# A change to a kernel

A Trainium2 kernel in raw Bass. Each change is traced through the code before it is run; then its result is given, and at the end why.

## The inputs

From the reference program:

~~~python
D_MODEL = 1024
BATCH = 1
SEQ = 1024
DEPTH = 1
PLE_DIM = 256
D_CONF = D_MODEL // 2
D_SC = D_MODEL // 2
N_GROUPS_CONF = 8
N_GROUPS_SC = 8
CONF_KERNEL = 31
SC_KERNEL = 3
FFN_KERNEL = 3
D_FF = 2816
EPS = 1e-6
W_IN_COLS = 2 * D_CONF + 3 * D_SC + 2 * D_MODEL
GRID_W = 64
CTX_LEN = 256
D_MIX = D_MODEL
D_ATTN = D_MIX // 2
D_POOL = D_MIX - D_ATTN
MLA_HEADS = 4
QK_NOPE_DIM = 128
QK_ROPE_DIM = 64
QK_HEAD_DIM = QK_NOPE_DIM + QK_ROPE_DIM
V_HEAD_DIM = D_ATTN // MLA_HEADS
Q_LORA_RANK = 256
KV_LORA_RANK = 128
ROPE_AXIS_DIM = QK_ROPE_DIM // 2
ROPE_BASE = 10000.0
POOL_WINDOWS = (2, 4, 8, 16)
POOL_GROUPS = len(POOL_WINDOWS)
POOL_GROUP_DIM = D_POOL // POOL_GROUPS
Q_BLOCK = 128
NORM_EPS = 1e-6
OFF_CQ = 0
OFF_CKV = OFF_CQ + Q_LORA_RANK
OFF_KR = OFF_CKV + KV_LORA_RANK
OFF_GA = OFF_KR + QK_ROPE_DIM
OFF_PIN = OFF_GA + D_ATTN
OFF_GP = OFF_PIN + D_POOL
D_IN_PROJ = OFF_GP + D_POOL
_drawn_inputs = setup_inputs
def setup_inputs(seed=0):
    out = dict(first_inputs(seed))
    for name, value in second_inputs(seed + 1).items():
        if name != "x":
            out[name + "_2"] = value
    return out
def setup_inputs(seed=0):
    import zlib
    import numpy as np
    out = dict(_drawn_inputs(seed))
    spreads = {}
    factors = {'b_gate': 8.0,
     'conv_a_b': 4.79,
     'ln_a_g': 3.21,
     'ln_a_b': 8.0,
     'conv_f_b': 6.214,
     'g_ple': 7.987,
     'ctx_2': 8.0,
     'c_ctx_2': 8.0,
     'b_mod_2': 5.488,
     'norm_g_2': 3.107,
     'q_lora_g_2': 8.0,
     'w_uq_2': 4.478,
     'kv_lora_g_2': 8.0,
     'q_norm_g_2': 8.0,
     'k_norm_g_2': 8.0,
     'pool_scale_2': 4.412}
    for name, (base, spread) in spreads.items():
        noise = np.random.default_rng([zlib.crc32(name.encode()), seed]).standard_normal(out[name].shape)
        drawn = base * np.exp(spread * noise) if base else spread * noise
        out[name] = __import__('jax').numpy.asarray(drawn.astype(out[name].dtype))
    for name, factor in factors.items():
        out[name] = (out[name] * factor).astype(out[name].dtype)
    return out
~~~

## The kernel

This version passes the check below. Parts that the changes do not touch are left out, as marked.

~~~python
import concourse.bass as bass
from concourse import mybir
from contextlib import ExitStack
F32 = mybir.dt.float32
F32R = mybir.dt.float32r
ALU = mybir.AluOpType
ACT = mybir.ActivationFunctionType
AX = mybir.AxisListType
P = 128
S = 1024
D = 1024
KD = D // P
# ... lines 13 to 21 left out
CTX = 256
NKEY = S + CTX
KT = NKEY // P
HEADS, NOPE, ROPE, VD = 4, 128, 64, 128
QH = NOPE + ROPE
# ... lines 27 to 32 stand in the diff
    [("conv_a_w", 124), ("conv_a_b", 4)],
    [("b_gate", 16), ("ln_a_g", 4), ("ln_a_b", 4), ("conv_b_w", 12), ("g_ffn", 8), ("conv_f_b", 22),
     ("g_ple", 8), ("g_final", 8), ("norm_g_2", 8), ("b_mod_2", 24), ("q_lora_g_2", 2),
# ... lines 36 to 38 left out
COL = {}
for _b, _bin in enumerate(ROWS):
# ... lines 41 to 44 left out
SLABS = {}
_at = 0
for _name, _n in (("glu", 2 * KC), ("short", 3 * KC), ("mix_b", 2 * KD), ("mix_a", 2 * KD), ("wo", KD),
                  ("ffn", 4), ("ffn_loop", 6 * (NCH - 1)), ("ffn_end", 2), ("w_ple", 2), ("ple", KD), ("ga", 4), ("mla_in", 4),
                  ("pin", 4), ("w_pool", 2), ("pool", 4), ("heads", HEADS), ("out", KD), ("end", 0)):
    SLABS[_name] = _at
    _at += _n
JOBS = {}
_at = 0
for _name, _n in (("x", 8), ("glu", 2 * KC), ("short", 3 * KC), ("mix_b", 2 * KD), ("mix_a", 2 * KD), ("wo", KD),
                  ("ffn", 4), ("ctx", 2), ("p", 2), ("ffn_loop", 12 * (NCH - 1)), ("ffn_end", 8),
                  ("ple", 2 * KD), ("ga", 4), ("mla_in", 6), ("pin", 4), ("pool", 8), ("heads", 0),
                  ("out", KD), ("end", 0)):
    JOBS[_name] = _at
    _at += _n
class Lin:
    def __init__(self, c, n=0, i=0):
        self.c, self.n, self.i = c, n, i
    def __add__(self, k):
        return Lin(self.c + k, self.n, self.i)
    def val(self, k=0):
        return self.c + k + self.n * self.i if self.n else self.c + k
    def half(self):
        return self.c // 2 + (self.n // 2) * self.i if self.n else self.c // 2
    @property
    def slot(self):
        assert self.n % 2 == 0
        return self.c % 2
# ... lines 73 to 75 left out
def build_program(nc, A, out, ydram):
    KB4 = 4096
    TB = 4160
    def at(name, shape, dtype, offset):
        return nc.alloc_sbuf_tensor_at(name, shape, dtype, offset=offset)
# ... lines 81 to 85 left out
    o_xbh = o_xal + 8 * KB4
    o_xbl = o_xbh + 8 * KB4
    o_r = o_xbl + 8 * KB4
    o_c = o_r + 8 * KB4
    o_t = o_c + 3648
    o_rbc = o_t + 4 * TB
# ... lines 92 to 95 left out
    XAh = at("xa_hi", [P, 8, S], F32R, o_xah)
    XAl = at("xa_lo", [P, 8, S], F32R, o_xal)
    XBh = at("xb_hi", [P, 8, S], F32R, o_xbh)
    XBl = at("xb_lo", [P, 8, S], F32R, o_xbl)
# ... lines 100 to 111 left out
    xs = at("x_scaled", [P, 2, D], F32, o_r + 3 * KB4)
    sqj = [at(f"sq_junk{k}", [P, D], F32, o_r + (5 + 2 * k) * KB4) for k in range(2)]
    rows = at("rows", [P, 3, P], F32, o_r + 6 * KB4)
    LPAD = TAPS_A - 1
    gpad = at("glu_pad", [P, KC, S + LPAD + 2], F32, o_r)
    conv = at("conv_a", [P, KC, S], F32, o_xbl)
    modw = at("w_mod", [P, 2, H], F32, o_xah + 6 * KB4)
    modw0 = [at(f"w_mod_first{k}", [P, 4, H], F32, o) for k, o in enumerate((o_xah + 2 * KB4, o_xal + 2 * KB4))]
    modacc = at("mod_acc", [P, 2, H], F32, o_xah + 7 * KB4)
    xcols = [at("x_columns_0", [P, 4, S], F32, o_xbl + 4 * KB4), at("x_columns_1", [P, 4, S], F32, o_xbh + 4 * KB4)]
# ... lines 122 to 132 left out
    wpoolh = at("w_pool_hi", [P, 4, P], F32R, o_t + 15360)
    wpooll = at("w_pool_lo", [P, 4, P], F32R, o_t + 15360 + 2048)
    ga = at("silu_gate_a", [P, HEADS, S], F32, o_xal)
    cosb = at("cosb", [ROPE, S], F32, o_xah)
# ... lines 137 to 147 stand in the diff
    U3 = at("u3", [P, NKEY], F32, o_t + 15360)
    upad = at("u_pad", [P, TB // 4], F32, o_xah)
    wA = at("win_a", [P, TB // 4], F32, o_xah + TB)
# ... lines 151 to 157 stand in the diff
    KNh = at("kn_hi", [P, NKEY], F32R, o_xbh + 12288)
    KNl = at("kn_lo", [P, NKEY], F32R, o_xbh + 17408)
    KRs = at("kr_hi_hi", [P, NKEY], F32R, o_xbh + 22528)
    KRl = at("kr_lo_lo", [P, NKEY], F32R, o_xbh + 27648)
    Vh = at("v_hi", [P, KT, 2 * VD], F32R, o_xbh + 32768)
# ... lines 163 to 169 stand in the diff
    Pr = [at(f"prob{k}", [P, NKEY], F32, o_t + KT * 2 * P * 4 + 5120 * k) for k in range(2)]
    ybuf = at("y_back", [P, 8, S], F32, o_xbh)
    yout = at("out_t", [P, 2, S], F32, o_xbl)
# ... lines 173 to 176 left out
    def sem(name):
        if name not in sems:
            sems[name] = nc.alloc_semaphore(name)
        return sems[name]
    def pair(job, a=0, b=1024, p=P):
        return PS[0:p, 1024 * job.slot + a:1024 * job.slot + b]
    def x_pair(job):
        return PS[:, ST + 1024 * job.slot:ST + 1024 * (job.slot + 1)]
    def f32(ap):
        return ap.bitcast(F32)
# ... lines 187 to 195 left out
    pair_free = [sem("pair_free0"), sem("pair_free1")]
    job_done, split_done, slab_begun = sem("job_done"), sem("split_done"), sem("slab_begun")
    def free(job):
        return pair_free[job.slot], job.half() + 1
    def settle(engine):
        engine.wait_ge(sem("consts_in"), 48)
    def sync_program(sp):
        def load(slab, dst_cols, src, first=False):
            if not first:
                sp.wait_ge(split_done, slab.val(-1))
            sp.dma_start(dst_cols, src).then_inc(raw_in[slab.slot], 16)
        def slab8(slab, w, c, first=False):
            load(slab, raw[:, slab.slot, :].rearrange("p (k n) -> p k n", n=P),
                 w[:, ds(c, P)].rearrange("(k p) n -> p k n", p=P), first)
# ... lines 210 to 213 left out
        L = Lin(SLABS["glu"])
        def x_rows(t, n, arrived):
            sp.dma_start(xn[:, t:t + n, :], A["x"][0, t * P:(t + n) * P, :].rearrange("(t p) f -> p t f", p=P)).then_inc(sem(arrived), 16)
        x_rows(0, 1, "x_in0")
        sp.dma_start(gbc[:, :], A["g_mix"][0:1, :].to_broadcast([P, D])).then_inc(sem("consts_in"), 16)
# ... lines 219 to 221 left out
        sp.wait_ge(sem("xs_ready"), 1)
        x_rows(4, 2, "x_in0")
        slab8(L + 1, w_in, 0, True)
        sp.wait_ge(sem("xs_ready"), 2)
# ... lines 226 to 235 left out
        def x_columns(u, m):
            to = xcols[u][:, m, :] if isinstance(m, int) else xcols[u][:, ds(m), :].rearrange("p o n -> p (o n)")
            sp.dma_start(to.rearrange("p (t f) -> p t f", f=P),
                         A["x"][0, :, ds(m * P + u * 4 * P, P)].rearrange("(t p) f -> p t f", p=P)).then_inc(sem(f"x_in{u}"), 16)
        for name, c, w2, a, b, off in (("mix_b", 3584, A["w_b_out"][0], 0, 3, 5), ("mix_b", 3584, A["w_b_out"][0], 3, 8, -3),
                                       ("mix_a", 2560, A["w_a_out"][0], 0, 2, 0), ("mix_a", 2560, A["w_a_out"][0], 2, 6, 0),
                                       ("mix_a", 2560, A["w_a_out"][0], 6, 8, 0)):
            if (name, a) == ("mix_a", 2):
                sp.wait_ge(job_done, JOBS["mix_a"])
# ... lines 245 to 261 left out
        sp.wait_ge(job_done, JOBS["ffn"])
        sp.dma_start(cstage[:, :, :], A["ctx_2"][0].rearrange("(t p) f -> p t f", p=P)).then_inc(sem("ctx_p_in"), 16)
        sp.dma_start(pstage[:, :, :], A["p"][0, 0].rearrange("(t p) f -> p t f", p=P)).then_inc(sem("ctx_p_in"), 16)
# ... lines 265 to 267 left out
        def mod_rows(k, g):
            sp.wait_ge(sem("mod_mac"), g * 16 + (2 * k + 15))
            sp.dma_start(modw[:, k % 2, :], A["w_mod_2"][0][k * P:(k + 1) * P, ds(g * H + H, H)]).then_inc(sem(f"modw_in{k % 2}"), 16)
# ... lines 271 to 279 left out
        L = Lin(SLABS["ffn_end"])
# ... lines 281 to 283 left out
        with sp.Fori(0, KD // 2) as q:
            for u in range(2):
                slab8(Lin(SLABS["ple"] + u, 2, q), A["w_ple_gate"][0], q * (2 * P) + u * P)
        w2 = A["w_in_2"][0]
        L = Lin(SLABS["ga"])
        for i in range(4):
            slab8(L + i, w2, OFF_GA + i * P)
        sp.wait_ge(sem("rf_bc"), 1)
        sp.dma_start(cosb[:, :], A["rope_cos"]).then_inc(sem("rope_in"), 16)
        sp.dma_start(sinb[:, :], A["rope_sin"]).then_inc(sem("rope_in"), 16)
        for m in range(8):
            sp.wait_ge(sem("y_ready"), m + 1)
            sp.dma_start(ydram[m], R[:, m, :]).then_inc(sem("y_out"), 16)
        L = Lin(SLABS["mla_in"])
# ... lines 298 to 311 stand in the diff
            src = raw[:, L.slot, :]
            load(L, src[:, 0:NOPE], w_kv[:, h * 2 * P:h * 2 * P + NOPE])
            q2 = src[:, NOPE:NOPE + 4 * P].rearrange("p (k c) -> p k c", c=2 * P)
            sp.dma_start(q2[:, :, 0:QH],
                         w_q[:, h * QH:(h + 1) * QH].rearrange("(k p) n -> p k n", p=P)).then_inc(sem(f"head_w{h % 2}"), 16)
            pairs = w_q[:, h * QH + NOPE:(h + 1) * QH].rearrange("(k p) (a u j) -> p k a u j", p=P, u=2, j=16)
            for k in range(2):
                swap = q2[:, k, QH:2 * P].rearrange("p (a u j) -> p a u j", u=2, j=16)
                for u in range(2):
                    sp.dma_start(swap[:, :, u, :], pairs[:, k, :, 1 - u, :]).then_inc(sem(f"head_w{h % 2}"), 16)
            if h % 2 == 0:
                sp.dma_start(src[:, 5 * P:7 * P].rearrange("p (g n) -> p g n", n=VD),
                             w_kv[:, h * 2 * P:(h + 2) * 2 * P].rearrange("p (g n) -> p g n", n=2 * P)[:, :, NOPE:NOPE + VD]
# ... lines 325 to 332 stand in the diff
        L = Lin(SLABS["out"])
        slab8(L, A["w_out_2"][0], 0)
        slab8(L + 1, A["w_out_2"][0], P)
        sp.wait_ge(sem("y_out"), 8 * 16)
        sp.wait_ge(sem("pv_done"), 4 * HEADS)
        for m in range(8):
            sp.dma_start(ybuf[:, m, :], ydram[m]).then_inc(sem("y_in"), 16)
        for m in range(2, 8):
            slab8(L + m, A["w_out_2"][0], m * P)
        for m in range(8):
            sp.wait_ge(sem("on_ready"), m + 1)
            sp.dma_start(out[0, :, m * P:(m + 1) * P].rearrange("(t p) f -> p t f", p=P),
                         onat[:, m % 2, :, :]).then_inc(sem(f"out_done{m % 2}"), 16)
        for k in range(2):
            sp.wait_ge(sem(f"out_done{k}"), 4 * 16)
    def pool_program(pool, n_slabs):
        def split(slab, first=False, lag=0, hi=None, lo=None, n=1024):
# ... lines 350 to 355 left out
            if not first:
                pool.wait_ge(slab_begun, slab.val(-lag))
            nc.gpsimd.tensor_tensor(small[:, 30 + slab.slot:31 + slab.slot], ones[:, 0:1], ones[:, 0:1], ALU.mult)
            nc.gpsimd.tensor_scalar(hi, src, 1.0, 0.0, ALU.mult, ALU.add).then_inc(sem("split_hi"), 1)
            pool.wait_ge(sem("split_hi"), slab.val(1))
            nc.gpsimd.tensor_tensor(lo, src, f32(hi), ALU.subtract).then_inc(split_done, 1)
# ... lines 362 to 402 left out
    def tensor_program(pe):
# ... lines 404 to 415 left out
        def gemm(job, slab, rh, rl, kts, wcol, new_slab=True, n=1024, each_k=None, waited=KD, order=None,
                 col0=0, p=P, begins=1, weights=None, between=None):
            if job.n or job.c >= 2:
                pe.wait_ge(pair_free[job.slot], job.half())
            if new_slab:
                pe.wait_ge(split_done, slab.val(1))
            cuts = [(a, min(a + H, n)) for a in range(0, n, H)]
            order = order or range(kts)
            for n_k, k in enumerate(order):
                if between is not None:
                    between(n_k)
                if each_k is not None and k < waited:
                    pe.wait_ge(each_k[0], each_k[1] + (k + 1))
                if weights is None:
                    w = slice(wcol(k), wcol(k) + P)
                    wh, wl = whi[0:p, slab.slot, w], wlo[0:p, slab.slot, w]
                else:
                    wh, wl = (x[0:p, wcol(k)[0], wcol(k)[1]] for x in weights)
                last = split_products(
                    [pair(job, a, b) for a, b in cuts], wh, wl,
                    [rh[0:p, k, col0 + a:col0 + b] for a, b in cuts],
                    [rl[0:p, k, col0 + a:col0 + b] for a, b in cuts],
                    k == order[0], k == order[-1], begins if new_slab and k == order[0] else None)
            last.then_inc(job_done, 1)
        def w8(k):
            return k * P
        def transposes(job, srcs):
            if job.n or job.c >= 2:
                pe.wait_ge(pair_free[job.slot], job.half())
            for j, src in enumerate(srcs):
                last = nc.tensor.transpose(pair(job, j * P, j * P + P), src, ident[:, :])
            last.then_inc(job_done, 1)
# ... lines 448 to 510 left out
        J, L = Lin(JOBS["mix_b"]), Lin(SLABS["mix_b"])
# ... lines 512 to 524 left out
        J, L = Lin(JOBS["mix_a"]), Lin(SLABS["mix_a"])
# ... lines 526 to 531 left out
        for m in range(KD):
# ... lines 533 to 537 left out
            gemm(Lin(JOBS["wo"] + m), Lin(SLABS["wo"] + m), XAh, XAl, KD, w8, each_k=(sem("mx_lo"), 0) if m == 0 else None)
        def ffn_down(J, L, slot, begins=1):
# ... lines 540 to 550 left out
        J, L = Lin(JOBS["ffn"]), Lin(SLABS["ffn"])
# ... lines 552 to 575 left out
        J, L = Lin(JOBS["ffn_end"]), Lin(SLABS["ffn_end"])
# ... lines 577 to 583 left out
        J, L = Lin(JOBS["ple"]), Lin(SLABS["ple"])
        gemm(J, L, XBh, XBl, KD, w8, each_k=(sem("fx_lo"), 8))
# ... lines 586 to 596 left out
        J, L = Lin(JOBS["ga"]), Lin(SLABS["ga"])
        for i in range(4):
            gemm(J + i, L + i, XBh, XBl, KD, w8, each_k=(sem("h_lo"), 0) if i == 0 else None)
        J, L = Lin(JOBS["mla_in"]), Lin(SLABS["mla_in"])
        pe.wait_ge(sem("h_lo"), 9)
        for k in range(2):
            gemm(J + 2 * k, L + k, XBh, XBl, KD, w8)
            gemm(J + (2 * k + 1), L + k, hch, hcl, KD, w8, new_slab=False, n=CTX)
        for k in range(2):
            gemm(J + (4 + k), L + (2 + k), XBh, XBl, KD, w8)
        pe.wait_ge(sem("kr_sb"), 2)
        for a in (0, H):
            last = mm(PS[0:ROPE, ST + a:ST + a + H], rotm[:, :], krT[:, a:a + H], start=True, stop=True)
        last.then_inc(sem("rot_pe"), 1)
        pe.wait_ge(sem("kr_sq"), 2)
        for t in range(KT):
            last = mm(PS[:, SC + 32 + t:SC + 33 + t], sqkr[:, t * P:(t + 1) * P], ones[0:ROPE, 0:1], start=True, stop=True)
        column_sums(sqck, KT, 0, sem("ck_sq"), 2)
        J, L = Lin(JOBS["pin"]), Lin(SLABS["pin"])
        gemm(J, L, XBh, XBl, KD, w8)
        pe.wait_ge(sem("krot_mul"), 1)
        broadcast(dgck[:, :, :], KT, 6)
        column_sums(cqs[:, 0, :], 8, 16, sem("cq_ss"), 1)
# ... lines 620 to 629 stand in the diff
            mm(out, wh, rl, start=False, stop=False)
            return f, mm(out, wl, rh, start=False, stop=final)
        def key_product(h, c):
            w = slice(0, NOPE)
            slot = Lin(SLABS["heads"] + h).slot
            k = slice(H * c, min(H * (c + 1), NKEY))
            first, last = three(PS[:, k], whi[:, slot, w], wlo[:, slot, w], CKh[:, k], CKl[:, k])
# ... lines 637 to 682 left out
        def scores(g, a, k0, k1, sums=None):
# ... lines 684 to 695 left out
            mm(o, QRs[:, q], KRs[:, k], start=False, stop=False)
            if sums is not None:
                query_sum(sums + 3)
            return mm(o, QRs[:, q], KRl[:, k], start=False, stop=True)
        def pv(g):
# ... lines 701 to 709 left out
                mm(o, Vh[:, k, v], PTh[:, k, :], start=k == 0, stop=False)
                mm(o, Vh[:, k, v], PTl[:, k, :], start=False, stop=False)
                last = mm(o, Vl[:, k, v], PTh[:, k, :], start=False, stop=k == KT - 1)
# ... lines 713 to 720 stand in the diff
            pe.wait_ge(split_done, L.val(1))
            if h:
                pe.wait_ge(sem("s_read"), 8 * h)
                turn(before, 0)
            key_product(h, 0).then_inc(sem("kn_pe"), 1)
# ... lines 726 to 731 stand in the diff
            query_product(h, 0, NOPE, 3)
            if h:
                turn(before, 3)
# ... lines 735 to 747 left out
            if h % 2 == 0:
# ... lines 749 to 751 left out
                for i in range(KT // 2):
                    for k in (2 * i, 2 * i + 1):
                        keys = slice(k * P, (k + 1) * P)
                        o = PS[:, H * (2 + i) + 2 * P * (k % 2):H * (2 + i) + 2 * P * (k % 2 + 1)]
                        mm(o, CKh[:, keys], whi[:, L.slot, wv], start=True, stop=False)
# ... lines 757 to 762 left out
            pe.wait_ge(sem("kr_lo"), 2)
# ... lines 764 to 814 left out
        J, L = Lin(JOBS["out"]), Lin(SLABS["out"])
        for m in range(9):
            if m < 8:
                gemm(J + m, L + m, XAh, XAl, KD, w8, each_k=(sem("br_lo"), 0) if m == 0 else None, waited=4,
# ... lines 819 to 827 left out
    def one(f):
        return f[0], 1
# ... lines 830 to 833 left out
    rql, rqs = small[:, 88:96], small[:, 96:104]
# ... lines 835 to 839 left out
    def scalar_program(act):
        fn = nc.scalar.activation
# ... lines 842 to 907 left out
        def gate_sigmoid(name, a, b, c0):
            with act.Fori(a, b) as m:
                J = Lin(JOBS[name], 2, m)
                act.wait_ge(job_done, J.val(1))
                act.wait_ge(pair_free[1], (J + 1).half())
                fn(T[0][:, 0:S], pair(J), ACT.Sigmoid, bias=dcol("b_gate", m + c0)).then_inc(*one(free(J)))
# ... lines 914 to 924 left out
        fn(rbc[:, :], PS[:, ST:ST + S], ACT.Copy).then_inc(sem("rbc_ready"), 1)
        for i in range(4):
            act.wait_ge(sem("ln_n"), i + 1)
            fn(conv[:, i, :], conv[:, i, :], ACT.Silu, scale=col("ln_a_g", i), bias=col("ln_a_b", i)).then_inc(sem("a_silu"), 1)
            act.wait_ge(sem("a_silu"), i + 1)
            fn(XBh[:, i, :], conv[:, i, :], ACT.Copy).then_inc(sem("branch_hi"), 1)
        gate_sigmoid("mix_b", 7, 8, 8 - 3)
        gate_sigmoid("mix_a", 0, 8, 0)
        for m in range(8):
            act.wait_ge(sem("mix_done"), m + 1)
            if m == 0:
                act.wait_ge(job_done, JOBS["wo"])
            fn(XAh[:, m, :], R[:, m, :], ACT.Copy).then_inc(sem("mx_hi"), 1)
        with act.Fori(0, KD // 2) as q:
            for u in range(2):
# ... lines 940 to 943 left out
                fn(T[0][:, 0:S], PS[:, ST:ST + S], ACT.Copy).then_inc(sem("xt_sb"), 1)
                act.wait_ge(pair_free[u], (J + 0).half() + 1)
                fn(tile(XBh, m), tile(R, m), ACT.Copy, scale=dcol("g_ffn", m)).then_inc(sem("fx_hi"), 1)
# ... lines 947 to 960 left out
        fn(rbc[:, :], PS[:, ST:ST + S], ACT.Copy).then_inc(sem("rbc_ready"), 1)
        def ffn_chunk(n, slot):
            for k in range(2):
# ... lines 964 to 966 left out
                fn(XAh[:, 2 * slot + k, :], T[3][:, 0:S], ACT.Copy).then_inc(sem("f_hi"), 1)
        ffn_chunk(0, 0)
        for t in range(2):
            J = Lin(JOBS["ctx"] + t)
            act.wait_ge(job_done, J.val(1))
            fn(ctxT[:, :, t * P:(t + 1) * P], pair(J).rearrange("p (m n) -> p m n", n=P), ACT.Copy).then_inc(*one(free(J)))
        for k in range(2):
            J = Lin(JOBS["p"] + k)
            act.wait_ge(job_done, J.val(1))
            fn(XAh[:, 4 + k, :], pair(J), ACT.Copy).then_inc(sem("pt_hi"), 1)
# ... lines 977 to 981 left out
        for m in range(KD):
            act.wait_ge(*free(Lin(JOBS["ffn_end"] + m)))
            fn(XBh[:, m, :], R[:, m, :], ACT.Copy, scale=col("g_ple", m)).then_inc(sem("fx_hi"), 1)
# ... lines 985 to 990 left out
        fn(rbc[:, :], PS[:, ST:ST + S], ACT.Copy).then_inc(sem("rbc_ready"), 1)
# ... lines 992 to 1002 left out
        fn(rbc[:, :], PS[:, ST:ST + S], ACT.Copy).then_inc(sem("rh_bc"), 1)
        act.wait_ge(sem("bc_pe"), 5)
        fn(T[3][:, 0:S], PS[:, ST:ST + S], ACT.Copy).then_inc(sem("rf_bc"), 1)
        for m in range(8):
# ... lines 1007 to 1011 left out
            fn(XBh[:, m, :], T[2][:, 0:S], ACT.Copy).then_inc(sem("h_hi"), 1)
# ... lines 1013 to 1015 left out
        fn(hch[:, :, :], ctxT[:, :, :], ACT.Copy).then_inc(sem("h_hi"), 1)
        for i in range(4):
            J = Lin(JOBS["ga"] + i)
            act.wait_ge(job_done, J.val(1))
            fn(ga[:, i, :], pair(J), ACT.Silu).then_inc(*one(free(J)))
        J = Lin(JOBS["mla_in"])
        for k, (j, a, b) in enumerate(((J, 0, S), (J + 1, S, NKEY))):
            act.wait_ge(job_done, j.val(1))
            if k == 0:
                act.wait_ge(sem("y_ready"), 8)
            fn(sqck[:, a:b], pair(j, 0, b - a), ACT.Square).then_inc(sem("ck_sq"), 1)
            fn(ckvT[:, a:b], pair(j, 0, b - a), ACT.Copy).then_inc(*one(free(j)))
        for k, (j, a, b) in enumerate(((J + 2, 0, S), (J + 3, S, NKEY))):
            act.wait_ge(job_done, j.val(1))
            fn(sqkr[:, a:b], pair(j, 0, b - a, ROPE), ACT.Square).then_inc(sem("kr_sq"), 1)
            fn(krT[:, a:b], pair(j, 0, b - a, ROPE), ACT.Copy, scale=col("k_norm_g_2", 1, ROPE)).then_inc(sem("kr_sb"), 1)
        for k in range(2):
            j = J + (4 + k)
            act.wait_ge(job_done, j.val(1))
            fn(cqs[:, k, :], pair(j), ACT.Square).then_inc(sem("cq_sq"), 1)
            if k == 0:
                act.wait_ge(sem("y_out"), 8 * 16)
            fn(CQh[:, k, :], pair(j), ACT.Copy, scale=col("q_lora_g_2", k)).then_inc(sem("cq_hi"), 1)
# ... lines 1039 to 1073 stand in the diff
                act.wait_ge(sem("pv_done"), g)
            act.wait_ge(sem("pt_pe"), 6 * g + j + 1)
            o = H * (5 + j % 2)
            fn(PTh[:, k0:k1, P * a:P * (a + 1)], PS[:, o:o + (k1 - k0) * P].rearrange("p (t n) -> p t n", n=P),
               ACT.Copy).then_inc(sem("pt_hi_"), 1)
# ... lines 1079 to 1083 left out
        for h in range(HEADS):
            before = 4 * h - 1
            for c in range(3):
                if h:
                    turned_hi(before, c)
                k = slice(H * c, min(H * (c + 1), NKEY))
                act.wait_ge(sem("kn_pe"), 3 * h + c + 1)
                fn(KNh[:, k], PS[:, k], ACT.Copy, scale=col("k_norm_g_2", 0)).then_inc(sem("kn_hi"), 1)
            for c in range(3):
                k = slice(H * c, min(H * (c + 1), NKEY))
                act.wait_ge(sem("kn_lo"), 3 * h + c + 1)
# ... lines 1095 to 1100 stand in the diff
                turned_hi(before, 4)
            act.wait_ge(sem("nope_pe"), 2 * h + 1)
            fn(QNh[:, 0:H], PS[:, 0:H], ACT.Copy, scale=col("q_norm_g_2", 0)).then_inc(sem("qn_hi"), 1)
            if h:
# ... lines 1105 to 1110 stand in the diff
            fn(QRs[0:ROPE, :], qwork[0:ROPE, :], ACT.Copy).then_inc(sem("qr_hi"), 1)
            act.wait_ge(sem("k_var"), h + 1)
            fn(ksd, kvar, ACT.Sqrt, scale=1.0 / QH, bias=eps_col).then_inc(sem("k_sd"), 1)
            act.wait_ge(sem("qn_lo"), 2 * h + 2)
            fn(sqk[:, H:S], PS[:, H:S], ACT.Square).then_inc(sem("qn_sq"), 1)
            if h % 2 == 0:
                for i in range(KT // 2):
                    act.wait_ge(sem("v_pe"), 5 * (h // 2) + i + 1)
                    fn(Vh[:, 2 * i:2 * i + 2, :], PS[:, H * (2 + i):H * (3 + i)].rearrange("p (t n) -> p t n", t=2),
                       ACT.Copy).then_inc(sem("v_hi"), 1)
            for j, (k0, k1) in enumerate(((0, 4), (4, 8), (8, 10))):
# ... lines 1122 to 1125 left out
                fn(rkbc[:, k0 * P:k1 * P], PS[:, o:o + (k1 - k0) * P], ACT.Copy).then_inc(sem("kbc_read"), 1)
# ... lines 1127 to 1140 left out
        for h in range(HEADS):
            fn(XAh[:, h, :], ga[:, h, :], ACT.Copy).then_inc(sem("br_hi"), 1)
        for m in range(8):
# ... lines 1144 to 1146 left out
            fn(onat[:, m % 2, :, :].rearrange("p t n -> p (t n)"), PS[:, ST:ST + S], ACT.Copy).then_inc(sem("on_ready"), 1)
    def vector_program(dve):
        tt, ts, stt = nc.vector.tensor_tensor, nc.vector.tensor_scalar, nc.vector.scalar_tensor_tensor
# ... lines 1150 to 1154 left out
        def rstd(n, width, cols, count, roots, dg=None, dcount=None, at_col=0, to=None):
            dve.wait_ge(sem("cols_pe"), cols)
            ts(var[:, 0:n], PS[:, SC + at_col:SC + at_col + n], 1.0 / width, EPS, ALU.mult, ALU.add).then_inc(sem("var"), 1)
            dve.wait_ge(sem("sd"), count)
            to = rcp[:, 0:n] if to is None else to
            nc.vector.reciprocal(to, sd[:, 0:n]).then_inc(sem("rcp"), 1)
            dve.wait_ge(sem("rcp"), roots)
            if dg is not None:
                diagonals(dg, n, to)
# ... lines 1164 to 1177 left out
        for t in range(9):
            if t < 8:
                dve.wait_ge(sem("row_rcp"), t + 1)
                if t >= 2:
                    dve.wait_ge(job_done, t - 1)
# ... lines 1183 to 1185 left out
            if t >= 1:
                J = Lin(JOBS["x"] + t - 1)
                dve.wait_ge(sem("x_hi"), t)
                tt(XAl[:, :, (t - 1) * P:t * P], x_pair(J).rearrange("p (m n) -> p m n", n=P),
                   f32(XAh[:, :, (t - 1) * P:t * P]), ALU.subtract).then_inc(*one(free(J)))
# ... lines 1191 to 1206 left out
        def read_mod(g):
            dve.wait_ge(sem("mod_pe"), g + 1)
            if isinstance(g, int):
                to, bias = mod_sb[:, 4 * g:4 * g + 4, :], tab[:, COL["b_mod_2"] + 4 * g:COL["b_mod_2"] + 4 * g + 4]
            else:
                to, bias = mod_sb[:, ds(g * 4, 4), :], tab[:, ds(g * 4 + COL["b_mod_2"], 4)]
# ... lines 1213 to 1222 left out
        def glu_product(i):
            J = Lin(JOBS["glu"], 2, i)
            dve.wait_ge(*free(J))
            dve.wait_ge(job_done, J.val(2))
            tt(tile(gpad, i, LPAD, LPAD + S), pair(J + 1), T[0][:, 0:S], ALU.mult).then_inc(*one(free(J + 1)))
# ... lines 1228 to 1376 left out
        def down(J, q, u):
            for m in range(8):
                dve.wait_ge(job_done, J.val(m + 1))
                tt(R[:, m, :], pair(J + m), R[:, m, :], ALU.add).then_inc(*one(free(J + m)))
# ... lines 1381 to 1390 left out
        for k in range(2):
            J = Lin(JOBS["p"] + k)
            dve.wait_ge(sem("pt_hi"), k + 1)
            tt(XAl[:, 4 + k, :], pair(J), f32(XAh[:, 4 + k, :]), ALU.subtract).then_inc(*one(free(J)))
# ... lines 1395 to 1408 left out
        for m in range(KD + 1):
            if m < KD:
                J = Lin(JOBS["ffn_end"] + m)
                dve.wait_ge(job_done, J.val(1))
                tt(R[:, m, :], pair(J), R[:, m, :], ALU.add).then_inc(*one(free(J)))
            if m >= 1:
                dve.wait_ge(sem("fx_hi"), 8 + m)
                stt(XBl[:, m - 1, :], R[:, m - 1, :], col("g_ple", m - 1), f32(XBh[:, m - 1, :]), ALU.mult, ALU.subtract).then_inc(sem("fx_lo"), 1)
# ... lines 1417 to 1426 left out
        with dve.Fori(0, KD) as m:
            J = Lin(JOBS["ple"], 2, m)
            dve.wait_ge(job_done, J.val(1))
            tt(T[0][:, 0:S], pair(J), rbc[:, :], ALU.mult).then_inc(*one(free(J)))
            dve.wait_ge(job_done, J.val(2))
            dve.wait_ge(sem("pg_sig"), m + 1)
            tt(T[2][:, 0:S], pair(J + 1), T[1][:, 0:S], ALU.mult).then_inc(*one(free(J + 1)))
# ... lines 1434 to 1445 left out
        rstd(8, D, 5, 4, 4, to=rf)
# ... lines 1447 to 1463 left out
        for m in range(9):
# ... lines 1465 to 1468 left out
            if m >= 1:
                dve.wait_ge(sem("h_hi"), m)
                tt(XBl[:, m - 1, :], T[2][:, 0:S], f32(XBh[:, m - 1, :]), ALU.subtract).then_inc(sem("h_lo"), 1)
        dve.wait_ge(sem("h_hi"), 9)
        tt(hcl[:, :, :], ctxT[:, :, :], f32(hch[:, :, :]), ALU.subtract).then_inc(sem("h_lo"), 1)
# ... lines 1474 to 1478 left out
        after_all(*one(free(Lin(JOBS["mla_in"] + 3))))
# ... lines 1480 to 1482 left out
        tt(U3[0:ROPE, 0:S], PS[0:ROPE, ST:ST + S], sinb[:, :], ALU.mult).then_inc(sem("krot_mul"), 1)
        tt(krot[:, 0:S], krT[:, 0:S], cosb[:, :], ALU.mult).then_inc(sem("krot_done"), 1)
        nc.vector.tensor_copy(krot[:, S:NKEY], krT[:, S:NKEY]).then_inc(sem("krot_done"), 1)
        dve.wait_ge(sem("krot_mul"), 1)
        dve.wait_ge(sem("krot_done"), 2)
        tt(krot[:, 0:S], krot[:, 0:S], U3[0:ROPE, 0:S], ALU.add).then_inc(sem("krot_done"), 1)
        for k in range(2):
            J = Lin(JOBS["mla_in"] + 4 + k)
            dve.wait_ge(sem("cq_hi"), k + 1)
            stt(CQl[:, k, :], pair(J), col("q_lora_g_2", k), f32(CQh[:, k, :]), ALU.mult, ALU.subtract).then_inc(sem("cq_lo"), 1)
            after_all(*one(free(J)))
# ... lines 1494 to 1497 left out
        rstd(KT, 128, 6, 6, 5, dgck[:, :, :])
        dve.wait_ge(sem("bc_pe"), 6)
        stt(ckvT[:, :], ckvT[:, :], col("kv_lora_g_2", 0), PS[:, ST:ST + NKEY], ALU.mult, ALU.mult).then_inc(sem("ck_f"), 1)
        dve.wait_ge(sem("ck_hi"), 1)
        tt(CKl[:, :], ckvT[:, :], f32(CKh[:, :]), ALU.subtract).then_inc(sem("ck_lo"), 1)
        for x in (upad, wA, wB):
# ... lines 1504 to 1511 stand in the diff
                dst = wA if s % 2 == 0 else wB
                sh = 1 << s
                ln -= sh
                if s:
                    dve.wait_ge(sem("win"), n[0])
# ... lines 1517 to 1555 stand in the diff
            dve.wait_ge(sem("pt_hi_"), 6 * g + j + 1)
            o = H * (5 + j % 2)
            cols = slice(P * a, P * (a + 1))
            tt(PTl[:, k0:k1, cols], PS[:, o:o + (k1 - k0) * P].rearrange("p (t n) -> p t n", n=P),
               f32(PTh[:, k0:k1, cols]), ALU.subtract).then_inc(sem("pt_lo"), 1)
        def maxima(g, a):
# ... lines 1562 to 1565 left out
            nc.vector.tensor_tensor_reduce(out=Pr[a][:, :], in0=PS[:, NKEY * a:NKEY * (a + 1)], in1=rkbc[:, :], scale=1.0,
# ... lines 1567 to 1579 left out
        for h in range(HEADS):
            before = 4 * h - 1
            def key_lo(c):
                k = slice(H * c, min(H * (c + 1), NKEY))
                dve.wait_ge(sem("kn_hi"), 3 * h + c + 1)
                stt(KNl[:, k], PS[:, k], col("k_norm_g_2", 0), f32(KNh[:, k]), ALU.mult, ALU.subtract).then_inc(sem("kn_lo"), 1)
            def query_lo(c):
                q = slice(H * c, H * (c + 1))
                dve.wait_ge(sem("qn_hi"), 2 * h + c + 1)
                stt(QNl[:, q], PS[:, q], col("q_norm_g_2", 0), f32(QNh[:, q]), ALU.mult, ALU.subtract).then_inc(sem("qn_lo"), 1)
# ... lines 1590 to 1600 left out
            if h == 0:
                dve.wait_ge(sem("rope_in"), 48)
                ts(csq[:, :], csq[:, :], col("q_norm_g_2", 1), None, ALU.mult).then_inc(sem("cs_set"), 1)
                dve.wait_ge(sem("cs_set"), 1)
            dve.wait_ge(sem("qr_sq"), h + 1)
            tt(qwork[0:ROPE, :], PS[ROPE:P, 3 * H:5 * H], csq[ROPE:P, :], ALU.mult).then_inc(sem("qr_a"), 1)
# ... lines 1607 to 1612 stand in the diff
            if h:
                turned_lo(before, 5)
# ... lines 1615 to 1618 left out
            tt(QRs[ROPE:P, :], qwork[0:ROPE, :], f32(QRs[0:ROPE, :]), ALU.subtract).then_inc(sem("qr_lo"), 1)
# ... lines 1620 to 1623 left out
            if h % 2 == 0:
                for i in range(KT // 2):
                    dve.wait_ge(sem("v_hi"), 5 * (h // 2) + i + 1)
                    tt(Vl[:, 2 * i:2 * i + 2, :], PS[:, H * (2 + i):H * (3 + i)].rearrange("p (t n) -> p t n", t=2),
                       f32(Vh[:, 2 * i:2 * i + 2, :]), ALU.subtract).then_inc(sem("v_lo"), 1)
            dve.wait_ge(sem("qsum_pe"), h + 1)
            tt(tmp8, PS[:, SC + 272:SC + 280], rql, ALU.mult).then_inc(sem("qf"), 1)
            dve.wait_ge(sem("qf"), h * 4 + 1)
            tt(tmp8, tmp8, rql, ALU.mult).then_inc(sem("qf"), 1)
# ... lines 1633 to 1637 left out
            stt(rqs, tmp8, SCALE, rql, ALU.mult, ALU.mult).then_inc(sem("qf"), 1)
# ... lines 1639 to 1660 left out
        for h in range(HEADS):
            dve.wait_ge(sem("br_hi"), h + 1)
            tt(XAl[:, h, :], ga[:, h, :], f32(XAh[:, h, :]), ALU.subtract).then_inc(sem("br_lo"), 1)
        for m in range(8):
            J = Lin(JOBS["out"] + m)
            dve.wait_ge(job_done, J.val(1))
# ... lines 1667 to 1670 left out
            stt(yout[:, m % 2, :], pair(J), mod_sb[:, 16 + m, 0:1], ybuf[:, m, :], ALU.mult, ALU.add).then_inc(sem("yo_ready"), 1)
# ... lines 1672 to 1714 left out
def kernel(**inputs):
# ... lines 1716 to 1720 left out
    for name, a in [(n, inputs[n]) for n in _NAMES] + list(shape_constants().items()):
        a = np.ascontiguousarray(a)
        arrays[f"in_{name}"] = a
        A[name] = nc.dram_tensor(f"in_{name}", a.shape, mybir.dt.from_np(a.dtype), kind="ExternalInput").ap()
# ... lines 1725 to 1729 left out
~~~

## The check

Each version is built for the chip and then run in the instruction-level simulator with its race detector on. The run must end, and the outputs must be finite and agree with the reference within bounds. A version can fail by a data race, a semaphore race, a deadlock, NaN or inf, wrong values, a read of memory that it has not written, or a refusal by the build. The simulator fills memory that was never written with NaN and refuses most reads of bytes that still belong to an earlier tile.

## Change 1, to the kernel above

~~~diff
--- before.py
+++ after.py
@@ -27,6 +27,7 @@
 EPS = 1e-6
 SCALE = QH ** -0.5
 WINDOWS = (2, 4, 8, 16)
+GROUPS = (3, 2, 1, 0)
 IN2 = 1984
 OFF_CKV, OFF_KR, OFF_GA, OFF_PIN, OFF_GP = 256, 384, 448, 960, 1472
 ROWS = [
@@ -137,11 +138,11 @@
     sinb = at("sinb", [ROPE, S], F32, o_xah + KB4)
     sqck = at("sq_ckv", [P, NKEY], F32, o_xah + 2 * KB4)
     dgck = at("diag_ckv", [P, KT, P], F32, o_xah + 2 * KB4)
-    CKh = at("ck_hi", [P, NKEY], F32R, o_r)
-    CKl = at("ck_lo", [P, NKEY], F32R, o_r + 5120)
-    CQh = at("cq_hi", [P, 2, S], F32R, o_r + 10240)
-    CQl = at("cq_lo", [P, 2, S], F32R, o_r + 18432)
-    krot = at("k_rot", [ROPE, NKEY], F32, o_r + 26624)
+    CKh = at("ck_hi", [P, NKEY], F32R, o_r + 1024)
+    CKl = at("ck_lo", [P, NKEY], F32R, o_r + 6144)
+    CQh = at("cq_hi", [P, 2, S], F32R, o_r + 11264)
+    CQl = at("cq_lo", [P, 2, S], F32R, o_r + 19456)
+    krot = at("k_rot", [ROPE, NKEY], F32, o_r + 27648)
     ckvT = at("ckv_t", [P, NKEY], F32, o_t)
     krT = at("kr_t", [ROPE, NKEY], F32, o_t + 5120)
     sqkr = at("sq_kr", [ROPE, NKEY], F32, o_t + 10240)
@@ -151,7 +152,7 @@
     wB = at("win_b", [P, TB // 4], F32, o_xah + 2 * TB)
     inv = at("inv_cnt", [P, S], F32, o_t + 5120)
     pl = at("pooled", [P, S], F32, o_t)
-    sgp = at("silu_gate_p", [P, S], F32, o_t + 5120)
+    sgp = at("silu_gate_p", [P, S], F32, o_rbc)
     QNh = at("qn_hi", [P, S], F32R, o_xbh)
     QNl = at("qn_lo", [P, S], F32R, o_xbh + 4096)
     QRs = at("qr_hi_lo", [P, S], F32R, o_xbh + 8192)
@@ -163,7 +164,7 @@
     Vl = at("v_lo", [P, KT, 2 * VD], F32R, o_xbh + 43008)
     sqk = at("sq_head", [P, NKEY], F32, o_xbh + 53248)
     qwork = at("q_rope_work", [P, S], F32, o_xbh + 58368)
-    csq = at("cos_sin_q", [P, S], F32, o_r + 26624)
+    csq = at("cos_sin_q", [P, S], F32, o_xbh + 62464)
     PTh = at("pt_hi", [P, KT, 2 * P], F32R, o_xah)
     rkbc = at("k_scale_bc", [P, NKEY], F32, o_xah + KT * 2 * P * 4)
     PTl = at("pt_lo", [P, KT, 2 * P], F32R, o_t)
@@ -298,14 +299,14 @@
         for k, c in enumerate((OFF_CKV, OFF_KR, 0, P)):
             slab8(L + k, w2, c)
         L = Lin(SLABS["pin"])
-        for gq in range(4):
-            slab8(L + gq, w2, OFF_PIN + gq * P)
+        for n, gq in enumerate(GROUPS):
+            slab8(L + n, w2, OFF_PIN + gq * P)
         for u in range(2):
             slab = Lin(SLABS["w_pool"] + u)
             load(slab, raw[:, slab.slot, 0:2 * P].rearrange("p (g n) -> p g n", n=P),
                  A["w_pool_2"][0, 2 * u:2 * u + 2].rearrange("g p n -> p g n"))
-        for gq in range(4):
-            slab8(Lin(SLABS["pool"] + gq), w2, OFF_GP + gq * P)
+        for n, gq in enumerate(GROUPS):
+            slab8(Lin(SLABS["pool"] + n), w2, OFF_GP + gq * P)
         w_kv, w_q = A["w_ukv_2"][0], A["w_uq_2"][0]
         def head_slab(h):
             L = Lin(SLABS["heads"] + h)
@@ -325,8 +326,7 @@
                              ).then_inc(sem(f"head_w{h % 2}"), 16)
         head_slab(0)
         head_slab(1)
-        sp.wait_ge(sem("kr_hi"), 2)
-        sp.wait_ge(sem("kr_lo"), 1)
+        sp.wait_ge(job_done, JOBS["pool"] + 7)
         sp.dma_start(csq[:, :], A["rope_q"]).then_inc(sem("rope_in"), 16)
         head_slab(2)
         head_slab(3)
@@ -620,10 +620,10 @@
         for gq in range(1, 4):
             gemm(J + gq, L + gq, XBh, XBl, KD, w8, begins=3 if gq == 2 else 1)
         J, L = Lin(JOBS["pool"]), Lin(SLABS["pool"])
-        for gq in range(4):
-            gemm(J + 2 * gq, L + gq, XBh, XBl, KD, w8)
-            pe.wait_ge(sem("pool_lo"), gq + 1)
-            gemm(J + (2 * gq + 1), None, XAh[:, 4 + gq:5 + gq, :], XAl[:, 4 + gq:5 + gq, :], 1,
+        for n, gq in enumerate(GROUPS):
+            gemm(J + 2 * n, L + n, XBh, XBl, KD, w8)
+            pe.wait_ge(sem("pool_lo"), n + 1)
+            gemm(J + (2 * n + 1), None, XAh[:, 4 + gq:5 + gq, :], XAl[:, 4 + gq:5 + gq, :], 1,
                  lambda k: (gq, slice(0, P)), new_slab=False, weights=(wpoolh, wpooll))
         def three(out, wh, wl, rh, rl, first=True, final=True):
             f = mm(out, wh, rh, start=first, stop=False)
@@ -713,8 +713,7 @@
             last.then_inc(sem("pv_done"), 1)
         pe.wait_ge(sem("ck_lo"), 1)
         pe.wait_ge(sem("cq_lo"), 2)
-        for s in range(2):
-            pe.wait_ge(pair_free[s], JOBS["heads"] // 2)
+        pe.wait_ge(pair_free[0], JOBS["heads"] // 2)
         for h in range(HEADS):
             L = Lin(SLABS["heads"] + h)
             before = 4 * h - 1
@@ -726,6 +725,8 @@
             key_product(h, 1).then_inc(sem("kn_pe"), 1)
             if h:
                 turn(before, 1)
+            if h == 0:
+                pe.wait_ge(pair_free[1], JOBS["heads"] // 2)
             key_product(h, 2).then_inc(sem("kn_pe"), 1)
             if h:
                 turn(before, 2)
@@ -1039,35 +1040,32 @@
         root(KT, 6)
         act.wait_ge(sem("ck_f"), 1)
         fn(CKh[:, :], ckvT[:, :], ACT.Copy).then_inc(sem("ck_hi"), 1)
-        for gq in range(4):
-            J = Lin(JOBS["pin"] + gq)
-            if gq == 0:
+        def gate_silu(n):
+            J = Lin(JOBS["pool"] + 2 * n)
+            act.wait_ge(job_done, J.val(1))
+            if n >= 1:
+                act.wait_ge(sem("pool_ready"), 4 + n)
+            fn(sgp[:, :], pair(J), ACT.Silu).then_inc(*one(free(J)))
+        def pool_high(n):
+            act.wait_ge(sem("pool_ready"), n + 1)
+            fn(XAh[:, 4 + GROUPS[n % 4], :], pl[:, :], ACT.Copy).then_inc(sem("pool_hi"), 1)
+        for n, gq in enumerate(GROUPS):
+            J = Lin(JOBS["pin"] + n)
+            if n == 0:
                 act.wait_ge(sem("krot_done"), 3)
                 act.wait_ge(sem("pads2_zero"), 3)
             else:
-                act.wait_ge(sem("pool_ready"), gq)
+                act.wait_ge(sem("pool_ready"), n)
             act.dma_start(inv[:, :], A["inv_cnt"][gq:gq + 1, :].to_broadcast([P, S])).then_inc(sem("inv_in"), 16)
             act.wait_ge(job_done, J.val(1))
             fn(upad[:, 8:8 + S], pair(J), ACT.Copy).then_inc(*one(free(J)))
-            act.wait_ge(sem("pool_ready"), gq + 1)
-            if gq == 0:
+            if n == 0:
                 act.wait_ge(sem("cols_pe"), 7)
-            fn(XAh[:, 4 + gq, :], pl[:, :], ACT.Copy).then_inc(sem("pool_hi"), 1)
-            if gq == 0:
                 root(8, 7)
-        for gq in range(4):
-            J = Lin(JOBS["pool"] + 2 * gq)
-            act.wait_ge(job_done, J.val(1))
-            if gq >= 1:
-                act.wait_ge(sem("pool_ready"), 4 + gq)
-            fn(sgp[:, :], pair(J), ACT.Silu).then_inc(*one(free(J)))
-            act.wait_ge(sem("pool_ready"), 4 + gq + 1)
-            fn(XAh[:, 4 + gq, :], pl[:, :], ACT.Copy).then_inc(sem("pool_hi"), 1)
-        act.wait_ge(sem("pool_lo"), 8)
-        for v in range(2):
-            fn(KRs[ROPE * v:ROPE * (v + 1), :], krot[:, :], ACT.Copy).then_inc(sem("kr_hi"), 1)
-        act.wait_ge(sem("kr_lo"), 1)
-        fn(KRl[ROPE:P, :], f32(KRl[0:ROPE, :]), ACT.Copy).then_inc(sem("kr_lo"), 1)
+            pool_high(n)
+        for n in range(4):
+            gate_silu(n)
+            pool_high(4 + n)
         def turned_hi(g, j):
             a, k0, k1 = ((0, 0, 4), (0, 4, 8), (0, 8, 10), (1, 0, 4), (1, 4, 8), (1, 8, 10))[j]
             if j == 0 and g >= 1:
@@ -1095,6 +1093,9 @@
                 fn(sqk[:, k], PS[:, k], ACT.Square).then_inc(sem("kn_sq"), 1)
             if h:
                 turned_hi(before, 3)
+            else:
+                for v in range(2):
+                    fn(KRs[ROPE * v:ROPE * (v + 1), :], krot[:, :], ACT.Copy).then_inc(sem("kr_hi"), 1)
             act.wait_ge(sem("rope_pe"), h + 1)
             fn(qwork[ROPE:P, :], PS[0:ROPE, 3 * H:5 * H], ACT.Square).then_inc(sem("qr_sq"), 1)
             if h:
@@ -1105,6 +1106,9 @@
                 turned_hi(before, 5)
             act.wait_ge(sem("qn_lo"), 2 * h + 1)
             fn(sqk[:, 0:H], PS[:, 0:H], ACT.Square).then_inc(sem("qn_sq"), 1)
+            if h == 0:
+                act.wait_ge(sem("kr_lo"), 1)
+                fn(KRl[ROPE:P, :], f32(KRl[0:ROPE, :]), ACT.Copy).then_inc(sem("kr_lo"), 1)
             act.wait_ge(sem("nope_pe"), 2 * h + 2)
             fn(QNh[:, H:S], PS[:, H:S], ACT.Copy, scale=col("q_norm_g_2", 0)).then_inc(sem("qn_hi"), 1)
             act.wait_ge(sem("qr_f"), h + 1)
@@ -1504,8 +1508,8 @@
             nc.vector.memset(x[:, :], 0.0).then_inc(sem("pads2_zero"), 1)
         dve.wait_ge(sem("pads2_zero"), 3)
         n = [0]
-        for gq in range(4):
-            J = Lin(JOBS["pin"] + gq)
+        for at_n, gq in enumerate(GROUPS):
+            J = Lin(JOBS["pin"] + at_n)
             dve.wait_ge(*free(J))
             src, ln = upad, TB // 4
             for s in range(gq + 1):
@@ -1517,39 +1521,34 @@
                 tt(dst[:, 0:ln], src[:, 0:ln], src[:, sh:sh + ln], ALU.add).then_inc(sem("win"), 1)
                 n[0] += 1
                 src = dst
+                if at_n == 0 and s == 1:
+                    rstd(8, 256, 7, 7, 6, at_col=16, to=rql)
             w = WINDOWS[gq]
             dve.wait_ge(sem("win"), n[0])
-            dve.wait_ge(sem("inv_in"), 16 * (gq + 1))
-            if gq >= 1:
-                dve.wait_ge(sem("pool_lo"), gq)
-                dve.wait_ge(sem("pool_hi"), gq)
+            dve.wait_ge(sem("inv_in"), 16 * (at_n + 1))
+            if at_n >= 1:
+                dve.wait_ge(sem("pool_lo"), at_n)
+                dve.wait_ge(sem("pool_hi"), at_n)
             else:
                 dve.wait_ge(sem("ck_lo"), 1)
             a = 8 - w // 2
             tt(pl[:, :], src[:, a:a + S], inv[:, :], ALU.mult).then_inc(sem("pl_mul"), 1)
-            dve.wait_ge(sem("pl_mul"), gq + 1)
+            dve.wait_ge(sem("pl_mul"), at_n + 1)
             tt(pl[:, :], pl[:, :], upad[:, 8:8 + S], ALU.subtract).then_inc(sem("pool_ready"), 1)
-            dve.wait_ge(sem("pool_hi"), gq + 1)
+            dve.wait_ge(sem("pool_hi"), at_n + 1)
             tt(XAl[:, 4 + gq, :], pl[:, :], f32(XAh[:, 4 + gq, :]), ALU.subtract).then_inc(sem("pool_lo"), 1)
-            if gq == 0:
-                rstd(8, 256, 7, 7, 6, at_col=16, to=rql)
-        for gq in range(4):
-            J = Lin(JOBS["pool"] + 2 * gq)
+        for at_n, gq in enumerate(GROUPS):
+            J = Lin(JOBS["pool"] + 2 * at_n)
             dve.wait_ge(job_done, J.val(2))
             dve.wait_ge(*free(J))
-            if gq == 0:
-                dve.wait_ge(sem("pool_lo"), 4)
-            else:
-                dve.wait_ge(sem("pool_lo"), 4 + gq)
+            dve.wait_ge(sem("pool_lo"), 4 + at_n)
             stt(pl[:, :], pair(J + 1), col("pool_scale_2", gq), sgp[:, :], ALU.mult, ALU.mult).then_inc(sem("pool_ready"), 1)
             after_all(*one(free(J + 1)))
-            dve.wait_ge(sem("pool_hi"), 4 + gq + 1)
+            dve.wait_ge(sem("pool_hi"), 4 + at_n + 1)
             tt(XAl[:, 4 + gq, :], pl[:, :], f32(XAh[:, 4 + gq, :]), ALU.subtract).then_inc(sem("pool_lo"), 1)
         nc.vector.memset(eps_col, EPS).then_inc(sem("eps_set"), 1)
         nc.vector.memset(lower[0:ROPE, :], 0.0).then_inc(sem("eps_set"), 1)
         nc.vector.memset(lower[ROPE:P, :], 1.0).then_inc(sem("eps_set"), 1)
-        dve.wait_ge(sem("kr_hi"), 2)
-        tt(KRl[0:ROPE, :], krot[:, :], f32(KRs[0:ROPE, :]), ALU.subtract).then_inc(sem("kr_lo"), 1)
         dve.wait_ge(sem("krc_in"), 1)
         def turned_lo(g, j):
             a, k0, k1 = ((0, 0, 4), (0, 4, 8), (0, 8, 10), (1, 0, 4), (1, 4, 8), (1, 8, 10))[j]
@@ -1607,6 +1606,9 @@
             if h:
                 turned_lo(before, 4)
             tt(PS[0:ROPE, 3 * H:5 * H], PS[0:ROPE, 3 * H:5 * H], csq[0:ROPE, :], ALU.mult).then_inc(sem("qr_a"), 1)
+            if h == 0:
+                dve.wait_ge(sem("kr_hi"), 2)
+                tt(KRl[0:ROPE, :], krot[:, :], f32(KRs[0:ROPE, :]), ALU.subtract).then_inc(sem("kr_lo"), 1)
             query_lo(0)
             dve.wait_ge(sem("qr_a"), 2 * h + 2)
             tt(qwork[0:ROPE, :], PS[0:ROPE, 3 * H:5 * H], qwork[0:ROPE, :], ALU.add).then_inc(sem("qr_f"), 1)
~~~

### Trace

1. Hunks in order.
 - `GROUPS = (3, 2, 1, 0)` is new.
 - `CKh` to `krot` move up 1024 bytes inside `o_r`.
 - `sgp` moves from `o_t + 5120` to `o_rbc`.
 - `csq` moves to `o_xbh + 62464`.
 - SP loads pin and gate slabs in `GROUPS` order, and the `csq` load now waits for `job_done` at pool+7.
 - PE uses trip n for jobs and `pool_lo`, and gq for the `XAh` tile and the `wpoolh`/`wpooll` index.
 - PE's `pair_free[1]` wait moves behind `key_product(0, 1)`.
 - ACT reorders the pool work. The `KRs` and `KRl` copies move into head 0.
 - DVE renumbers by `at_n`. The `rql` `rstd` moves into the first window loop, and the `KRl` subtraction moves into head 0.

2. Shifted `o_r` buffers. `CKh` 1024..6144, `CKl` 6144..11264, `CQh` 11264..19456, `CQl` 19456..27648, `krot` 27648..32768. The region is 8 × 4096 = 32768 bytes, so `krot` ends exactly at `o_c`. These five do not touch one another.

3. `csq` at its new place. `o_r` is `o_xbh + 65536`, so `csq` covers `o_xbh` 62464..66560, that is, the tail of `XBl` tile 7 and `o_r` 0..1024. `qwork` ends at 62464 and `CKh` starts at `o_r + 1024`, so both edges meet without overlap. Is `XBl` still being read when the DMA lands? Its last reader is the gate gemm with n=3, job pool+6, whose completion takes `job_done` to pool+7. `sp.wait_ge(job_done, JOBS["pool"] + 7)` closes that. `R[:, 0, :]` in the first 1024 bytes was last sent out under `y_out`. ACT waits for `y_out` at 128 before `CQh`, and the later PE jobs follow from ACT's releases.

4. Does the SP wait cause a cycle? Job pool+6 needs gate slab 3, loaded before `head_slab(0)`. The waits of `head_slab(0)` and `head_slab(1)` are splits of slabs two earlier, the last being gate slab 3. Nothing before pool+7 needs `csq`, so there is no cycle here.

5. PSUM at the start of head 0. `key_product(0, 0)` and `(0, 1)` write columns 0..512 and 512..1024, banks 0 and 1, pair slot 0. `pair_free[0]` at `JOBS["heads"] // 2` covers the even jobs. The last DVE reader, on job pool+7, uses slot 1, banks 2 and 3. `key_product(0, 2)` writes 1024..1280 in bank 2, after the added `pair_free[1]` wait. The split wait is therefore sound on the printed lines.

6. `sgp` at `o_rbc`. Sizes: `TB = 4160` and `o_rbc = o_t + 4 * TB`, so `o_rbc = o_t + 16640`. `sgp` is `[P, S]` fp32, 4096 bytes: `o_t` 16640..20736. Which buffers live there during the pool phase? `rbc` and `U3` (`o_t` 15360..20480) have had their printed uses. However `wpoolh` is `[P, 4, P]` at `o_t + 15360`, 2048 bytes: 15360..17408. `wpooll` is at `o_t + 17408`: 17408..19456. So `sgp` covers the last 768 bytes of `wpoolh` and all of `wpooll`. The old address, `o_t` 5120..9216, was clear of both. Are those weights still needed when `sgp` is written?

7. First trip, n=0, gq=3. PE runs gemm pool+0 in slot 0, which raises `job_done` to pool+1. It then waits for `pool_lo` at 1 and `pair_free[1]` (the release of pin+3), and starts job pool+1 with `wpoolh[:, 3, :]`, bytes 16896..17408, and `wpooll[:, 3, :]`, bytes 18944..19456. Both lie inside `sgp`. ACT, after `pool_high(3)`, runs `gate_silu(0)`: `act.wait_ge(job_done, J.val(1))` is met at pool+1, and the `if n >= 1` wait is skipped. It writes all of `sgp`. Its release goes to `pair_free[0]`, while job pool+1 waits on `pair_free[1]`.

8. Is there another order between them? ACT would have to wait for `job_done` at pool+2 to follow the weight read, and only DVE waits for `J.val(2)`. The reverse order would need PE to wait for `sgp` before pool+1. Its printed waits are `pool_lo` at 1 and the pin release, both earlier than the `sgp` write. Nothing orders ACT's write against PE's read of the same SBUF bytes. The architecture page of the Trainium skill says the engines run in parallel and are ordered only by semaphores. This is a data race on every schedule.

9. The next trip for comparison: n=1, gq=2. Job pool+3 waits on slot 1, released by DVE after it has read `sgp`, so the n=0 write is complete by then. PE reads `wpooll[:, 2, :]`, bytes 18432..18944, which now hold silu values, and the upper half of `wpoolh[:, 2, :]` (16384..16896) is damaged from 16640. n=3 reads `wpoolh[:, 0, :]` at 15360..15872 intact, but its `wpooll` slice is gone. The pooled branch would be wrong on a chip. These are finite numbers, so no NaN follows from it.

10. Remaining window order. At `at_n` = 0, gq = 3, s runs 0..3, and the `rstd` follows s=1. ACT's `root(8, 7)` follows the copy into `upad` and `cols_pe` at 7, without needing `pool_ready`, so DVE's wait for `sd` can be met. `inv_in` at 16 × (at_n+1), `pl_mul` at at_n+1 and `pool_hi`/`pool_lo` at at_n stay consistent. The internals of `root` are left out.

11. Moved `kr` work. ACT writes `KRs` before waiting for `rope_pe`. DVE waits for `kr_hi` at 2, writes `KRl[0:ROPE]`, then does `query_lo(0)`. ACT waits for `qn_lo` at 1 and `kr_lo` at 1, both already on DVE's path. PE waits for `kr_lo` at 2 later. `krot` no longer shares bytes with `csq`. No cycle appears.

12. Weighing. The shifted buffers, the `csq` gate and the split PSUM wait hold. The `sgp` move does not: it lies over `wpoolh` and `wpooll` while they are live. The first consequence is the unordered ACT write against PE's weight read in job pool+1, certain on every schedule, and the race detector should report it before the wrong pooled values can be compared. The forecast is a data race, with wrong values as the second candidate.

Verdict before the run: it fails with a data race (chance of passing: 3 in 100).

### Result

The version failed with a data race.

~~~text
RaceCondition: Single-core race (core 0)
WRITE(silu_gate_p_115) without proper synchronization with prior op READ(w_pool_hi_94) which is PE instruction #7116, but this WRITE is only synchronized with PE instructions through #7112.
Prior Instruction I-6242 :  PE Matmult out=[dt.float32@ps_set+1536:[[4096, 128], [1, 512]]] in=[dt.float32r@xa_lo_53_set+7680:[[8192, 128], [1, 512]], dt.float32r@w_pool_hi_94_set+384:[[512, 128], [1, 128]]] start_tensor_calc=False stop_tensor_calc=False tile_size=(128, 128) tile_position=(0, 0) 
Current Instruction I-1684 : ACT Activation wait:S[job_done]>=235 out=[dt.float32@silu_gate_p_115_set:[[1024, 128], [1, 1024]]] in=[dt.float32@ps_set:[[4096, 128], [1, 1024]], 0, 1, 0] func=ActivationFunctionType.Silu  update:S[pair_free0]++1
~~~

## Trying a fix

Steps 6 to 8 found it: the WRITE is `silu_gate_p` in `gate_silu(0)`, waiting `job_done` >= 235; the READ is PE #7116, `w_pool_hi` element 384, group 3, while ACT has PE only through #7112. `sgp` needs 4096 bytes clear of both weight tiles; `o_t + 5120` supplies them.

~~~diff
--- before.py
+++ after.py
@@ -153,5 +153,5 @@
     inv = at("inv_cnt", [P, S], F32, o_t + 5120)
     pl = at("pooled", [P, S], F32, o_t)
-    sgp = at("silu_gate_p", [P, S], F32, o_rbc)
+    sgp = at("silu_gate_p", [P, S], F32, o_t + 5120)
     QNh = at("qn_hi", [P, S], F32R, o_xbh)
     QNl = at("qn_lo", [P, S], F32R, o_xbh + 4096)
~~~

`sgp` at `o_t` 5120..9216 misses `pl`, which ends at 4096, and the weights from 15360. It shares bytes with `inv`, but `pool_high(3)` waits for `pool_ready` at 4, after the last `inv` read, before `gate_silu(0)`. `PTl` follows the last gate read on DVE. The group order, shifted buffers, `csq` move and later key work stay. The risk is a second race there, hidden until now and resting on left-out lines; a pass is likely. Chance of passing: 89 in 100.

The patched version passed the check.

The run confirms that the move to `o_t + 5120` removes the race; the patched version was not run on a chip. It cures the overlap without adding a wait. It gives up the new address of `sgp`: the gate shares bytes with `inv` again, so it depends on `gate_silu(0)` following `pool_high(3)`. The other hunks passed together and are not proven one by one.

## Why change 1 failed

The deciding rule comes from a skill page, the Trainium skill's architecture page: engines run in parallel and only semaphores order them. The addresses come from the code. The earlier kernel was protected by address alone, with the gate clear of both weight tiles. A chip would be harmed too (not run): job pool+3 waits for DVE's use of the first gate, so `wpooll[:, 2, :]` is overwritten before it is read.

The trace in hindsight. Steps 6 to 8 decided it and hold: the byte ranges, the ACT wait met at pool+1, and the absence of a wait for pool+2.

Step 10 left the internals of `root` open, step 9 leaned on the unprinted body of `after_all`, and step 3 on the unprinted base of `R`. The patched version keeps the shifted `o_r` buffers, the `csq` load, the split `pair_free` wait and the moved `kr` work, and it passed with them together. The wrong values of step 9, which no run reached, are absent there because the overlap is gone.

To carry over. When a change moves a buffer to a new base in hand-placed SBUF, resolve that base to bytes and list every tile over the range. For each one whose use may meet the new tile's, find the wait, the chain of waits or the explicit drain that puts its last use before the first new write, or the new tile's last use before its next write. Contents that are still to be read after the new write need bytes of their own.
